# A change to a kernel

A Trainium2 kernel in raw Bass. Each change is traced through the code before it is run; then its result is given, and at the end why.

## The inputs

From the reference program:

~~~python
D_MODEL = 1024
BATCH = 1
SEQ = 512
DEPTH = 2
CHUNK = 64
RMS_EPS = 1e-6
SSM_GROUP = 16
SSM_WIDTH = D_MODEL // 4
SSM_GROUPS = SSM_WIDTH // SSM_GROUP
SSM_STATE = 64
GMLP_HEADS = 4
GMLP_HEAD_DIM = 64
GMLP_WIDTH = GMLP_HEADS * GMLP_HEAD_DIM
GMLP_BLOCK = 128
ATT_HEADS = 8
ATT_HEAD_DIM = 64
ATT_WIDTH = ATT_HEADS * ATT_HEAD_DIM
KV_RANK = 128
IDX_HEADS = 4
IDX_DIM = 64
TOPK_MAX = 256
Q_BLOCK = 128
MIX_WIDTH = SSM_WIDTH + GMLP_WIDTH + ATT_WIDTH
IN_SIZES = (SSM_WIDTH, GMLP_WIDTH, GMLP_WIDTH, ATT_WIDTH, KV_RANK, IDX_HEADS * IDX_DIM, IDX_DIM, IDX_HEADS)
IN_WIDTH = sum(IN_SIZES)
IN_SPLITS = [sum(IN_SIZES[:i + 1]) for i in range(len(IN_SIZES) - 1)]
PEER_HEADS = 8
PEER_KEY_DIM = 128
PEER_N_KEYS = 128
PEER_N_EXPERTS = PEER_N_KEYS * PEER_N_KEYS
PEER_TOPK = 16
PEER_TOKEN_BLOCK = 128
kernel_name = "hybrid_s5_gmlp_dsa_peer_adaln"
~~~

The reference program's inputs, by name, type and shape:

~~~text
x: float32 [1, 512, 1024]
c: float32 [1, 1024]
norm1_g: float32 [2, 1024]
norm2_g: float32 [2, 1024]
w_mod: float32 [2, 1024, 6144]
b_mod: float32 [2, 6144]
w_in: float32 [2, 1024, 1732]
ssm_a_re_log: float32 [2, 16, 64]
ssm_a_im: float32 [2, 16, 64]
ssm_b_re: float32 [2, 16, 64, 16]
ssm_b_im: float32 [2, 16, 64, 16]
ssm_c_re: float32 [2, 16, 16, 64]
ssm_c_im: float32 [2, 16, 16, 64]
ssm_d: float32 [2, 256]
ssm_log_dt: float32 [2, 16]
ssm_w_glu: float32 [2, 256, 256]
ssm_b_glu: float32 [2, 256]
gmlp_w_sp: float32 [2, 4, 128, 128]
gmlp_b_sp: float32 [2, 4, 128]
kv_norm_g: float32 [2, 128]
w_uk: float32 [2, 8, 64, 128]
w_uv: float32 [2, 8, 128, 64]
w_out: float32 [2, 1024, 1024]
peer_w_q: float32 [2, 1024, 1024]
peer_k1: float32 [2, 128, 64]
peer_k2: float32 [2, 128, 64]
peer_u: float32 [2, 16384, 1024]
peer_v: float32 [2, 16384, 1024]
final_g: float32 [1024]
~~~

## The kernel

This version passes the check below. Parts that the changes do not touch are left out, as marked.

~~~python
import math
from contextlib import ExitStack
import concourse.bass as bass
from concourse import mybir
F32 = mybir.dt.float32
I32 = mybir.dt.int32
U32 = mybir.dt.uint32
ALU = mybir.AluOpType
ACT = mybir.ActivationFunctionType
AXX = mybir.AxisListType.X
D = 1024
T = 128
SEQ = 512
NB = SEQ // T
DEPTH = 2
KT = D // 128
EPS = 1e-6
IN_W = 1732
AH, AHD, RANK = 8, 64, 128
IH = 4
TOPK = 128
PH, PK, NKEY = 8, 16, 128
HK = PH * PK
NEXP = NKEY * NKEY
NR = 8
GB = 4
NBAT = HK // GB
AHEAD = NR // GB
NEG = -1e30
GONE = -3e38
GELU_A, GELU_S = 0.044715, math.sqrt(2.0 / math.pi)
C_V, C_Q, C_CKV, C_QI, C_KI, C_WI = 512, 768, 1280, 1408, 1664, 1728
GROUPS = [(0, 512), (512, 512), (1024, 512), (1536, IN_W - 1536)]
SHIFT1, SCALE1, GATE1, SHIFT2, SCALE2, GATE2 = range(6)
NAMES = """x_in ss1 h_ready hT_ps hT_sb proj_ps proj_sb ki_cached bu_ps bu_used prods y_ps glu_in glu_th
yg_ready z_ps z_th vn_ready ckvn_ready g_ps mix_ready ckvT_ps ckv_cached sc_ps relu_sb qa_ps qa_sb
lg_ps lg_used nmax exp_done p_ready pt_ps pt_sb o_ps o_sb yc_ps yc_sb out_ps x1_ready ss2 h2_ready
h2T_ps h2T_sb pq_ps pq_sb s_ps top_ready gexp routed chain act_pre act_th w_ready diag_ready dots
mixed xn_ready x_stored x1_loaded x1_saved cc_exp crep_ready e_ready e_ps mod_ps mod_added params c_loaded w_l0 w_l1
gain_in state_re debug""".split()
def build(nc, A, out, debug=None):
    ctx = ExitStack()
    with ctx:
        def sb(name, cols, dt=F32, rows=128):
            return ctx.enter_context(nc.sbuf_tensor(name, [rows, cols], dt))
        def ps(name, cols):
            return ctx.enter_context(nc.psum_tensor(name, [128, cols], F32))
# ... lines 48 to 78 left out
        py = ps("py", D)
        pj = [ps("pj0", 512), ps("pj1", 512)]
        pw = ps("pw", 4 * 512)
        x_mid = nc.dram_tensor("x_mid", [SEQ, D], F32, kind="Internal").ap()
        x_mix = nc.dram_tensor("x_mix", [SEQ, D], F32, kind="Internal").ap()
        ux = A["peer_u"].rearrange("l e d -> (l e) d")
        vx = A["peer_v"].rearrange("l e d -> (l e) d")
        def col(i, n=1):
            return cols[:, i:i + n]
        SS1, RS1, SS2, RS2, B128, LIMP, PCOL, HALF, ODD = range(9)
        V5, R5, MU, DEN, NM, RD, WSC, DSK, BGH, CACT, EVEN = 9, 14, 19, 23, 31, 39, 47, 51, 53, 55, 63
        S = {n: ctx.enter_context(nc.semaphore(n)) for n in NAMES}
        nums = sorted(s.num for s in S.values())
        assert nums == list(range(nums[0], nums[0] + len(nums)))
        arrive = ctx.enter_context(nc.semaphore("arrive"))
        go = {e: ctx.enter_context(nc.semaphore("go_" + e)) for e in ("pool", "act", "pe", "dve")}
        landU = [ctx.enter_context(nc.semaphore(f"landU{i}")) for i in range(NR)]
        landV = [ctx.enter_context(nc.semaphore(f"landV{i}")) for i in range(NR)]
        consts = ctx.enter_context(nc.semaphore("consts"))
        LAND = 16 * HK // NR
        NPAR = 35
        def meet(eng, name):
            eng.drain().then_inc(arrive, 1)
            eng.wait_ge(go[name], 1)
            eng.sem_inc(go[name], -1)
        def legs(eng, leg):
            if debug:
                leg(0, 0, True, None, 0)
                if debug == "two":
                    leg(0, 1, True, None, 0)
                return
            leg(0, 0, True, None, 0)
            with eng.Fori(1, NB) as b:
                leg(0, b, True, (0, b - 1), (b - 1) * LAND)
            leg(1, 0, True, (0, NB - 1), (NB - 1) * LAND)
            with eng.Fori(1, NB) as b:
                leg(1, b, True, (1, b - 1), (b + (NB - 1)) * LAND)
            leg(1, 0, False, (1, NB - 1), (2 * NB - 1) * LAND)
        block = ctx.enter_context(nc.Block())
        def is_first(b):
            return isinstance(b, int) and b == 0
# ... lines 120 to 133 left out
                def rows(ring, land, src, j, freed, idx):
                    for k in range(j * GB, (j + 1) * GB):
                        if k >= NR and g is not None:
                            pool.wait_ge(freed, k - NR + 1)
                        pool.indirect_dma_start(
                            out=ring[k % NR][:, :], out_offset=None, in_=src,
                            in_offset=bass.IndirectOffsetOnAxis(ap=idx[:, k % HK:k % HK + 1], axis=0),
                        ).then_inc(land[k % NR], 16)
# ... lines 142 to 156 left out
        def _(a):
            def leg(l, b, mixers, g, before):
                done = [0]
                def gathered(n):
                    if g is None:
                        return
                    while done[0] < n:
                        j = done[0]
                        if j < NBAT:
                            a.wait_ge(S["act_pre"], j + 1)
                            a.activation(atmp[:, (j % 2) * GB:(j % 2 + 1) * GB], atmp[:, (j % 2) * GB:(j % 2 + 1) * GB],
                                         ACT.Tanh, scale=GELU_S).then_inc(S["act_th"], 1)
                        if j >= 1:
                            a.wait_ge(S["w_ready"], j)
                            for k in range((j - 1) * GB, j * GB):
                                if k >= GB:
                                    a.wait_ge(S["mixed"], k - GB + 1)
                                a.activation(diag[:, (k % GB) * 128:(k % GB + 1) * 128], ident[:, :], ACT.Copy,
                                             scale=wbat[:, k % (2 * GB):k % (2 * GB) + 1]).then_inc(S["diag_ready"], 1)
                        done[0] += 1
                def copy(dst, src, sem):
                    a.activation(dst, src, ACT.Copy).then_inc(S[sem], 1)
                if mixers:
# ... lines 180 to 184 left out
                        gathered(2)
                        a.wait_ge(S["mod_added"], 24)
                    a.activation(hh[:, :], xs[:, :], ACT.Square, accum_out=col(SS1)).then_inc(S["ss1"], 1)
                    gathered(3)
                    for n in range(2):
                        a.wait_ge(S["hT_ps"], n + 1)
                        copy(hT[:, n * 512:(n + 1) * 512], pj[n][:, :], "hT_sb")
                    for n in range(4):
                        a.wait_ge(S["proj_ps"], n + 1)
                        wide = 512 if n < 3 else 260
                        copy(pr[:, n * 512:n * 512 + wide], pj[n % 2][:, 0:wide], "proj_sb")
                        if n < 3:
                            gathered(4 + n)
                    copy(kiT_all[:, bass.ds(b * T, T)], pj[1][:, 128:256], "ki_cached")
                    gathered(8)
                    a.wait_ge(S["ckvT_ps"], 1)
                    copy(ckvT_all[:, bass.ds(b * T, T)], pj[1][:, 256:384], "ckv_cached")
                    copy(ckv_all[:, bass.ds(b * T, T)], wk[:, 1664:1792], "ckv_cached")
                    a.wait_ge(S["glu_in"], 1)
                    a.activation(wk[:, 256:512], wk[:, 256:512], ACT.Tanh, scale=GELU_S).then_inc(S["glu_th"], 1)
                    gathered(9)
                    a.wait_ge(S["z_ps"], 1)
                    for j in range(2):
                        a.activation(wk[:, 512 + j * 128:640 + j * 128], pj[0][:, 256 + j * 128:384 + j * 128], ACT.Tanh,
# ... lines 209 to 214 left out
                        a.wait_ge(S["qa_ps"], n + 1)
                        a.activation(hh[:, n * 512:(n + 1) * 512], pj[n][:, :], ACT.Copy,
                                     scale=AHD ** -0.5).then_inc(S["qa_sb"], 1)
                    gathered(16)
                    def evac_p(h):
                        a.wait_ge(S["pt_ps"], h + 1)
                        if h >= 2:
                            a.wait_ge(S["o_ps"], h - 1)
                        copy(hT[:, (h % 2) * 512:(h % 2 + 1) * 512], pj[h % 2][:, :], "pt_sb")
                        if h in (3, 7):
                            a.wait_ge(S["o_ps"], h + 1)
                            if h == 3:
                                a.wait_ge(S["mix_ready"], 2)
                            copy(pr[:, (h // 4) * 512:(h // 4 + 1) * 512], pw[:, 1024:1536], "o_sb")
                    for h in range(AH):
# ... lines 230 to 233 left out
                                     ACT.Exp, bias=col(NM + h), accum_out=col(DEN + h)).then_inc(S["exp_done"], 1)
                        if h >= 1:
                            evac_p(h - 1)
                        gathered(16 + h // 2)
                    evac_p(AH - 1)
                    a.wait_ge(S["yc_ps"], 1)
                    copy(mixT[:, 512:1024], pw[:, 1536:2048], "yc_sb")
                    gathered(20)
                    a.wait_ge(S["x1_ready"], 2)
                    gathered(21)
                    a.activation(wk[:, 1024:2048], xs[:, :], ACT.Square, accum_out=col(SS2)).then_inc(S["ss2"], 1)
                    gathered(23)
                    for n in range(2):
                        a.wait_ge(S["h2T_ps"], n + 1)
                        copy(hT[:, n * 512:(n + 1) * 512], pj[n][:, :], "h2T_sb")
                    for n in range(2):
                        a.wait_ge(S["pq_ps"], n + 1)
                        copy(pr[:, n * 512:(n + 1) * 512], pj[n][:, :], "pq_sb")
                        if n == 0:
                            gathered(24)
                    gathered(29)
                    a.wait_ge(S["top_ready"], 1)
                    a.activation(gate_w[:, :], gate_w[:, :], ACT.Exp).then_inc(S["gexp"], 1)
                gathered(NBAT + 1)
# ... lines 258 to 260 left out
        def _(t):
            t.wait_ge(consts, 9)
            def leg(l, b, mixers, g, before):
                done = [0]
                def gathered(n):
                    if g is None:
                        return
                    while done[0] < n:
                        j = done[0]
                        if j >= 1:
                            for k in range((j - 1) * GB, j * GB):
                                t.wait_ge(S["diag_ready"], k + 1)
                                t.wait_ge(landV[k % NR], before + 16 * (k // NR + 1))
                                for c in range(2):
                                    mm = t.matmul(py[:, c * 512:(c + 1) * 512], diag[:, (k % GB) * 128:(k % GB + 1) * 128],
                                                  ringV[k % NR][:, c * 512:(c + 1) * 512], start=k == 0, stop=k == HK - 1)
                                mm.then_inc(S["mixed"], 1)
                        done[0] += 1
                def turn(dst, src, last=None):
                    m = t.transpose(dst, src, ident[:, :])
                    if last:
                        m.then_inc(S[last], 1)
                wn = [0]
                def weights():
                    n = wn[0]
                    wn[0] += 1
                    t.wait_ge(S[f"w_l{n % 2}"], 16 * (n // 2 + 1))
                    return wring[n % 2]
                if mixers:
# ... lines 290 to 315 left out
                    def across(dst, wt, gc, c0, width, last=None):
                        for k in range(KT):
                            mm = t.matmul(dst, wt[:, k * gc + c0:k * gc + c0 + width], hT[:, k * 128:(k + 1) * 128],
                                          start=k == 0, stop=k == KT - 1)
                        return mm
                    def along(dst, wt, gc, c0, width):
                        for k in range(KT):
                            mm = t.matmul(dst, hT[:, k * 128:(k + 1) * 128], wt[:, k * gc + c0:k * gc + c0 + width],
                                          start=k == 0, stop=k == KT - 1)
                        return mm
                    wt = weights()
                    for f in range(4):
                        mm = across(pj[0][:, f * 128:(f + 1) * 128], wt, 512, f * 128, 128)
                    mm.then_inc(S["proj_ps"], 1)
                    gathered(3)
                    wt = weights()
                    along(pj[1][:, 0:256], wt, 512, 0, 256)
                    for f in range(2):
# ... lines 334 to 340 left out
                                              BB[32 * q:32 * q + 32, j * 128:(j + 1) * 128],
                                              pr[32 * q:32 * q + 32, j * 128:(j + 1) * 128], start=True, stop=True)
                    mm.then_inc(S["bu_ps"], 1)
                    gathered(4)
                    wt = weights()
                    for f in range(2):
                        across(pj[0][:, f * 128:(f + 1) * 128], wt, 512, f * 128, 128)
                    along(pj[0][:, 256:384], wt, 512, 256, 128)
                    across(pj[0][:, 384:512], wt, 512, 384, 128).then_inc(S["proj_ps"], 1)
                    gathered(5)
                    wt = weights()
                    gc = GROUPS[3][1]
                    t.wait_ge(S["proj_sb"], 2)
                    across(pj[1][:, 0:128], wt, gc, 0, 128)
                    across(pj[1][0:64, 128:256], wt, gc, 128, 64)
                    across(pj[1][64:128, 128:256], wt, gc, 128, 64)
                    along(pj[1][:, 256:260], wt, gc, 192, 4).then_inc(S["proj_ps"], 1)
                    gathered(6)
                    t.wait_ge(S["prods"], 1)
                    t.wait_ge(S["proj_sb"], 3)
                    for j in range(2):
# ... lines 362 to 365 left out
                            for i, (C, at) in enumerate(((CCre, 0), (nCre, 2048), (nCim, 1024), (nCim, 3072))):
                                mm = t.matmul(dst, C[:, cs], wk[:, at + m * 128:at + (m + 1) * 128], start=i == 0, stop=i == 3)
                    mm.then_inc(S["y_ps"], 1)
                    gathered(7)
                    t.wait_ge(S["vn_ready"], 1)
                    t.wait_ge(S["ki_cached"], 1)
                    for h in range(4):
# ... lines 373 to 376 left out
                    t.wait_ge(S["ckvn_ready"], 1)
                    t.wait_ge(S["mix_ready"], 1)
                    turn(pj[1][:, 256:384], wk[:, 1664:1792], "ckvT_ps")
                    gathered(8)
                    t.wait_ge(S["yg_ready"], 1)
                    for jo in range(2):
                        for ji in range(2):
# ... lines 384 to 398 left out
                            mm = t.matmul(pj[n][:, i * 128:(i + 1) * 128], wuk[64 * n:64 * n + 64, i * 128:(i + 1) * 128],
                                          pr[64 * n:64 * n + 64, at:at + 128], start=True, stop=True)
                        mm.then_inc(S["qa_ps"], 1)
                    gathered(15)
                    t.wait_ge(S["relu_sb"], 4)
                    t.wait_ge(S["qa_sb"], 2)
                    def logits(h):
                        if h >= 2:
                            t.wait_ge(S["lg_used"], h - 1)
                        q = hh[:, (h % 2) * 512 + (h // 2) * 128:(h % 2) * 512 + (h // 2 + 1) * 128]
                        t.matmul(pw[:, (h % 2) * 512:(h % 2 + 1) * 512], q, ckvT_all[:, :],
                                 start=True, stop=True).then_inc(S["lg_ps"], 1)
                    def values(h):
                        t.wait_ge(S["p_ready"], h + 1)
                        if h >= 2:
                            t.wait_ge(S["pt_sb"], h - 1)
                        for s in range(4):
                            turn(pj[h % 2][:, s * 128:(s + 1) * 128], wk[:, 3072 + (h % 2) * 512 + s * 128:3200 + (h % 2) * 512 + s * 128],
                                 "pt_ps" if s == 3 else None)
                        t.wait_ge(S["pt_sb"], h + 1)
                        if h == 4:
                            t.wait_ge(S["o_sb"], 1)
                        for s in range(4):
                            mm = t.matmul(pw[:, 1024 + (h % 4) * 128:1152 + (h % 4) * 128], ckv_all[:, s * 128:(s + 1) * 128],
                                          hT[:, (h % 2) * 512 + s * 128:(h % 2) * 512 + (s + 1) * 128], start=s == 0, stop=s == 3)
                        mm.then_inc(S["o_ps"], 1)
                    for h in range(AH):
                        logits(h)
                        if h >= 1:
                            values(h - 1)
                        gathered(15 + h // 2)
                    values(AH - 1)
                    t.wait_ge(S["o_sb"], 2)
                    for h in range(AH):
                        mm = t.matmul(pw[64 * (h % 2):64 * (h % 2) + 64, 1536 + (h // 2) * 128:1664 + (h // 2) * 128],
                                      wuv[:, h * 64:(h + 1) * 64], pr[:, h * 128:(h + 1) * 128], start=True, stop=True)
                    mm.then_inc(S["yc_ps"], 1)
                    gathered(19)
                    t.wait_ge(S["yc_sb"], 1)
                    for n in range(2):
                        wt = weights()
                        for k in range(KT):
                            mm = t.matmul(pj[n][:, :], mixT[:, k * 128:(k + 1) * 128], wt[:, k * 512:(k + 1) * 512],
                                          start=k == 0, stop=k == KT - 1)
                        mm.then_inc(S["out_ps"], 1)
                    gathered(22)
                    t.wait_ge(S["h2_ready"], 1)
                    for k in range(KT):
                        turn(pj[k // 4][:, (k % 4) * 128:(k % 4 + 1) * 128], hh[:, k * 128:(k + 1) * 128],
                             "h2T_ps" if k % 4 == 3 else None)
                    t.wait_ge(S["h2T_sb"], 2)
                    for n in range(2):
                        wt = weights()
                        for f in range(4):
                            mm = across(pj[n][:, f * 128:(f + 1) * 128], wt, 512, f * 128, 128)
                        mm.then_inc(S["pq_ps"], 1)
                        if n == 0:
                            gathered(23)
                    t.wait_ge(S["pq_sb"], 2)
                    for half in range(2):
                        for f in range(PH):
                            mm = t.matmul(pw[:, (half * 8 + f) * 128:(half * 8 + f + 1) * 128], pr[64 * half:64 * half + 64, f * 128:(f + 1) * 128],
                                          kT[64 * half:64 * half + 64, :], start=True, stop=True)
                    mm.then_inc(S["s_ps"], 1)
                    gathered(28)
                gathered(NBAT + 1)
                meet(t, "pe")
            legs(t, leg)
        @block.vector
        def _(v):
# ... lines 469 to 479 left out
            def leg(l, b, mixers, g, before):
                done, chained = [0], [0]
                def link(ins):
                    chained[0] += 1
                    ins.then_inc(S["chain"], 1)
                    v.wait_ge(S["chain"], chained[0])
                def note(ins):
                    chained[0] += 1
                    ins.then_inc(S["chain"], 1)
                def settled():
                    v.wait_ge(S["chain"], chained[0])
                def weigh(j):
                    v.wait_ge(S["act_th"], j + 1)
                    s = slice((j % 2) * GB, (j % 2 + 1) * GB)
                    link(v.scalar_tensor_tensor(wbat[:, s], atmp[:, s], 1.0, abat[:, s], ALU.add, ALU.mult))
                    v.tensor_tensor(wbat[:, s], wbat[:, s], gate_g[:, j * GB:(j + 1) * GB], ALU.mult).then_inc(S["w_ready"], 1)
                def gathered(n):
                    if g is None:
                        return
                    while done[0] < n:
                        j = done[0]
                        if j < NBAT:
                            s = slice((j % 2) * GB, (j % 2 + 1) * GB)
                            for k in range(j * GB, (j + 1) * GB):
                                v.wait_ge(landU[k % NR], before + 16 * (k // NR + 1))
                                c = k % (2 * GB)
                                v.tensor_tensor_reduce(out=ringU[k % NR][:, :], in0=ringU[k % NR][:, :], in1=h2g[:, :],
                                                       scale=1.0, scalar=0.0, op0=ALU.mult, op1=ALU.add,
                                                       accum_out=abat[:, c:c + 1]).then_inc(S["dots"], 1)
                            v.wait_ge(S["dots"], (j + 1) * GB)
                            link(v.tensor_tensor(atmp[:, s], abat[:, s], abat[:, s], ALU.mult))
                            link(v.tensor_scalar(atmp[:, s], atmp[:, s], GELU_A, 1.0, ALU.mult, ALU.add))
                            v.tensor_tensor(atmp[:, s], atmp[:, s], abat[:, s], ALU.mult).then_inc(S["act_pre"], 1)
                        if j >= 1:
                            if j >= 3:
                                v.wait_ge(S["diag_ready"], (j - 2) * GB)
                            weigh(j - 1)
                        done[0] += 1
                def rsqrt(dst, src, bits):
                    tmp = bits.bitcast(F32)
                    link(v.tensor_scalar(bits, src.bitcast(I32), 1, None, ALU.logical_shift_right))
                    link(v.tensor_scalar(dst.bitcast(I32), bits, -1.0, float(0x5f3759df), ALU.mult, ALU.add))
                    for _ in range(3):
                        link(v.tensor_tensor(tmp, dst, dst, ALU.mult))
                        link(v.tensor_tensor(tmp, tmp, src, ALU.mult))
                        link(v.tensor_scalar(tmp, tmp, -0.5, 1.5, ALU.mult, ALU.add))
                        link(v.tensor_tensor(dst, dst, tmp, ALU.mult))
                def sm8(i):
                    return sm[:, i * 8:(i + 1) * 8]
# ... lines 529 to 629 left out
                    def by8(x):
                        return x.unsqueeze(2).broadcast_to([128, 8, 16])
                    def v3(x):
                        return x.rearrange("p (m h) -> p m h", m=8)
# ... lines 634 to 681 left out
                def mod(i, c0=0, n=D):
                    return modb[:, i * D + c0:i * D + c0 + n]
                def normed(ss, rs, scale, shift, ready):
                    link(v.tensor_scalar(col(ss), col(ss), 1.0 / D, EPS, ALU.mult, ALU.add))
                    rsqrt(col(rs), col(ss), it[:, 2:3])
                    link(v.scalar_tensor_tensor(hh[:, :], xs[:, :], col(rs), mod(scale), ALU.mult, ALU.mult))
                    v.tensor_tensor(hh[:, :], hh[:, :], mod(shift), ALU.add).then_inc(S[ready], 1)
                def mixer():
# ... lines 690 to 694 left out
                    gathered(1)
                    v.wait_ge(S["ss1"], 1)
                    normed(SS1, RS1, SCALE1, SHIFT1, "h_ready")
                    gathered(5)
                    v.wait_ge(S["bu_ps"], 1)
                    pq = pw[:, :].rearrange("p (q r x) -> p q r x", q=4, r=2)
                    bre, bim = pq[:, :, 0, :], pq[:, :, 1, :]
                    def q4(x):
                        return x.rearrange("p (q x) -> p q x", q=4)
                    t1, t2, t3, t4 = (wk[:, i * D:(i + 1) * D] for i in range(4))
                    cosq, sinq = q4(cosT[:, :]), q4(sinT[:, :])
# ... lines 706 to 710 left out
                    note(v.tensor_tensor(t1, t1, t2, ALU.add))
                    v.wait_ge(S["bu_used"], 1)
                    link(v.tensor_tensor(t3, t3, t4, ALU.subtract))
                    gathered(6)
                    for m in range(8):
                        ms = slice(m * 128, (m + 1) * 128)
                        mg = m8[:, m:m + 1].broadcast_to([128, 128])
                        note(v.tensor_tensor_scan(t2[:, ms], mg, t1[:, ms], state[:, m:m + 1], ALU.mult, ALU.add))
                        note(v.tensor_tensor_scan(t4[:, ms], mg, t3[:, ms], state[:, 8 + m:9 + m], ALU.mult, ALU.add))
                    settled()
                    gathered(7)
                    note(v.tensor_tensor(t1, t2, cosT[:, :], ALU.mult))
                    note(v.tensor_tensor(t3, t4, sinT[:, :], ALU.mult))
                    settled()
                    note(v.tensor_tensor(t2, t2, sinT[:, :], ALU.mult))
                    link(v.tensor_tensor(t4, t4, cosT[:, :], ALU.mult))
                    def last(x):
                        return x.rearrange("p (m t) -> p m t", m=8)[:, :, T - 1]
# ... lines 729 to 733 left out
                    def h4(x):
                        return x.rearrange("p (h d) -> p h d", h=4)
                    def bc4(x):
                        return x.unsqueeze(2).broadcast_to([128, 4, 64])
# ... lines 738 to 747 left out
                    rsqrt(col(R5, 5), col(V5, 5), it[:, 3:8])
                    v.tensor_tensor(h4(vc), h4(vc), bc4(col(R5, 4)), ALU.mult).then_inc(S["vn_ready"], 1)
                    v.scalar_tensor_tensor(wk[:, 1664:1792], ckv, col(R5 + 4), kvg[:, :], ALU.mult, ALU.mult).then_inc(S["ckvn_ready"], 1)
                    gathered(8)
                    v.wait_ge(S["g_ps"], 1)
                    v.tensor_tensor(mixT[:, 256:512], pj[1][:, 0:256], pr[:, 256:512], ALU.mult).then_inc(S["mix_ready"], 1)
                    y, yt = wk[:, 0:256], wk[:, 256:512]
# ... lines 755 to 761 left out
                    v.wait_ge(S["glu_th"], 1)
                    link(v.scalar_tensor_tensor(y, yt, 1.0, y, ALU.add, ALU.mult))
                    v.tensor_scalar(y, y, 0.5, None, ALU.mult).then_inc(S["yg_ready"], 1)
                    gathered(9)
                    v.wait_ge(S["z_th"], 2)
                    link(v.scalar_tensor_tensor(yt, wk[:, 512:768], 1.0, y, ALU.add, ALU.mult))
                    v.tensor_scalar(mixT[:, 0:256], yt, 0.5, None, ALU.mult).then_inc(S["mix_ready"], 1)
# ... lines 769 to 779 left out
                        link(v.scalar_tensor_tensor(sc, wk[:, 2048 + h * 512:2560 + h * 512], col(WSC + h), sc, ALU.mult, ALU.add))
                    link(v.tensor_tensor(sc, sc, am, ALU.add))
                    link(v.tensor_tensor(nd, am, nd, ALU.add))
                    gathered(10)
                    for r in range(TOPK // 8):
                        link(v.max(val[:, 0:8], sc))
                        link(v.match_replace(sc, val[:, 0:8], sc, GONE))
                        gathered(10 + (r + 1) * 6 // 16)
                    link(v.tensor_scalar(D_, sc, -2e38, NEG, ALU.is_gt, ALU.mult))
                    link(v.tensor_tensor(D_, D_, nd, ALU.add))
                    def scale_p(h):
                        v.wait_ge(S["exp_done"], h + 1)
                        link(v.reciprocal(col(RD + h), col(DEN + h)))
                        P = wk[:, 3072 + (h % 2) * 512:3584 + (h % 2) * 512]
                        v.tensor_scalar(P, P, col(RD + h), None, ALU.mult).then_inc(S["p_ready"], 1)
                    for h in range(AH):
# ... lines 796 to 798 left out
                        L = wk[:, 2048 + (h % 2) * 512:2560 + (h % 2) * 512]
# ... lines 800 to 802 left out
                        v.tensor_reduce(col(NM + h), L, AXX, ALU.max, negate=True).then_inc(S["nmax"], 1)
                        if h >= 1:
                            scale_p(h - 1)
                        gathered(16 + h // 2)
                    scale_p(AH - 1)
                    gathered(20)
                    for n in range(2):
                        v.wait_ge(S["out_ps"], n + 1)
                        ns = slice(n * 512, (n + 1) * 512)
                        link(v.tensor_tensor(wk[:, ns], pj[n][:, :], mod(GATE1, n * 512, 512), ALU.mult))
                        v.tensor_tensor(xs[:, ns], xs[:, ns], wk[:, ns], ALU.add).then_inc(S["x1_ready"], 1)
                    v.wait_ge(S["x1_ready"], 2)
                    gathered(21)
                    v.wait_ge(S["ss2"], 1)
                    normed(SS2, RS2, SCALE2, SHIFT2, "h2_ready")
                    gathered(24)
                    v.wait_ge(S["s_ps"], 1)
                    s16 = pw[:, :].rearrange("p (f n) -> p f n", f=16)
                    r16 = wk[:, 2048:4096].rearrange("p (f n) -> p f n", f=16)
# ... lines 822 to 826 left out
                    for f in range(16):
                        note(v.max_index(i16[:, f, 0:8], v16[:, f, 0:8], s16[:, f, :]))
                        note(v.match_replace(r16[:, f, :], v16[:, f, 0:8], s16[:, f, :], GONE))
                        if f % 8 == 7:
                            gathered(25 + f // 8)
                    settled()
                    for f in range(16):
                        note(v.max(v16[:, f, 8:16], r16[:, f, :]))
                    settled()
                    for f in range(16):
                        note(v.max_index(i16[:, f, 8:16], v16[:, f, 8:16], r16[:, f, :]))
                    settled()
                    gathered(27)
                    cand = wk[:, 0:2048].rearrange("p (h a b) -> p h a b", h=8, a=16)
                    va = val[:, 0:128].unsqueeze(2).broadcast_to([128, 128, 16]).rearrange("p (h a) b -> p h a b", h=8)
                    vb2 = val[:, 128:256].rearrange("p (h b) -> p h b", h=8).unsqueeze(2).broadcast_to([128, 8, 16, 16])
# ... lines 843 to 853 left out
                        note(v.max_index(cp8[:, h, 0:8], cv8[:, h, 0:8], c8[:, h, :]))
                        note(v.match_replace(d8[:, h, :], cv8[:, h, 0:8], c8[:, h, :], GONE))
                    settled()
                    gathered(28)
                    for h in range(PH):
                        note(v.max(cv8[:, h, 8:16], d8[:, h, :]))
                    settled()
                    for h in range(PH):
                        note(v.max_index(cp8[:, h, 8:16], cv8[:, h, 8:16], d8[:, h, :]))
                    settled()
                    gathered(29)
                    gw8 = gate_w[:, :].rearrange("p (h k) -> p h k", h=8)
                    v.tensor_tensor(gw8, cv8, cv8[:, :, 0:1].broadcast_to([128, 8, 16]), ALU.subtract).then_inc(S["top_ready"], 1)
                    pa, pb = hT[:, 768:896].bitcast(I32), hT[:, 896:1024].bitcast(I32)
# ... lines 868 to 879 left out
                    for src, half, dst in ((af, 0, e1), (bf, 1, e2)):
                        link(v.tensor_tensor(eq, src.unsqueeze(2).broadcast_to([128, 128, 16]),
                                             iota16[:, :].unsqueeze(1).broadcast_to([128, 128, 16]), ALU.is_equal))
                        keys = ixf[:, half * 128:(half + 1) * 128].rearrange("p (h a) -> p h a", h=8)
                        link(v.tensor_tensor(eq4, eq4, keys.unsqueeze(2).broadcast_to([128, 8, 16, 16]), ALU.mult))
                        link(v.tensor_reduce(dst, eq, AXX, ALU.add))
                        gathered(30)
                    link(v.tensor_scalar(e1, e1, float(NKEY), float(l * NEXP), ALU.mult, ALU.add))
                    link(v.tensor_tensor(e1, e1, e2, ALU.add))
                    link(v.tensor_copy(idx_w[:, :], e1))
# ... lines 890 to 924 left out
            def bcast(row, n=128):
                return row.partition_broadcast(n)
# ... lines 927 to 930 left out
                def weights(src, c0, width):
                    n = wn[0]
                    wn[0] += 1
                    if n >= 2:
                        sem, count = users[n - 2]
                        sp.wait_ge(S[sem], count)
                    sp.dma_start(wring[n % 2][:, 0:KT * width].rearrange("p (k c) -> p k c", k=KT),
                                 src.rearrange("(k p) c -> p k c", p=128)[:, :, c0:c0 + width]).then_inc(S[f"w_l{n % 2}"], 16)
                def par(dst, src):
                    sp.dma_start(dst, src, allow_slow_non_contiguous=True).then_inc(S["params"], 16)
                    npar[0] += 1
# ... lines 942 to 1015 left out
_INS = ["x", "c", "norm1_g", "norm2_g", "w_mod", "b_mod", "w_in", "ssm_a_re_log", "ssm_a_im", "ssm_b_re",
# ... lines 1017 to 1019 left out
DEBUG = None
def kernel(**inputs):
# ... lines 1022 to 1026 left out
    for name in _INS:
        a = np.ascontiguousarray(inputs[name])
        arrays[f"in_{name}"] = a
        A[name] = nc.dram_tensor(f"in_{name}", a.shape, mybir.dt.from_np(a.dtype), kind="ExternalInput").ap()
    out = nc.dram_tensor("out", (1, SEQ, D), F32, kind="ExternalOutput").ap()
# ... lines 1032 to 1035 left out
~~~

## The check

Each version is built for the chip and then run in the instruction-level simulator with its race detector on. The run must end, and the outputs must be finite and agree with the reference within bounds. A version can fail by a data race, a semaphore race, a deadlock, NaN or inf, wrong values, a read of memory that it has not written, or a refusal by the build. The simulator fills memory that was never written with NaN and refuses most reads of bytes that still belong to an earlier tile.

## Change 1, to the kernel above

~~~diff
--- before.py
+++ after.py
@@ -32,6 +32,15 @@
 C_V, C_Q, C_CKV, C_QI, C_KI, C_WI = 512, 768, 1280, 1408, 1664, 1728
 GROUPS = [(0, 512), (512, 512), (1024, 512), (1536, IN_W - 1536)]
 SHIFT1, SCALE1, GATE1, SHIFT2, SCALE2, GATE2 = range(6)
+PACE = {
+    "start": [3], "projected": [4, 5, 6, 7], "states": [8], "gated": [9],
+    "picked": [10 + (r + 1) * 6 // 16 for r in range(16)],
+    "heads": [16 + (3 * h + 1) // 4 for h in range(8)],
+    "values": [22], "x1": [23], "h2": [24], "queries": [25],
+    "routing": [26, 27, 28, 28, 29, 30],
+}
+def upto(stage, i=0):
+    return PACE[stage][i]
 NAMES = """x_in ss1 h_ready hT_ps hT_sb proj_ps proj_sb ki_cached bu_ps bu_used prods y_ps glu_in glu_th
 yg_ready z_ps z_th vn_ready ckvn_ready g_ps mix_ready ckvT_ps ckv_cached sc_ps relu_sb qa_ps qa_sb
 lg_ps lg_used nmax exp_done p_ready pt_ps pt_sb o_ps o_sb yc_ps yc_sb out_ps x1_ready ss2 h2_ready
@@ -185,7 +194,7 @@
                         gathered(2)
                         a.wait_ge(S["mod_added"], 24)
                     a.activation(hh[:, :], xs[:, :], ACT.Square, accum_out=col(SS1)).then_inc(S["ss1"], 1)
-                    gathered(3)
+                    gathered(upto("start"))
                     for n in range(2):
                         a.wait_ge(S["hT_ps"], n + 1)
                         copy(hT[:, n * 512:(n + 1) * 512], pj[n][:, :], "hT_sb")
@@ -194,15 +203,15 @@
                         wide = 512 if n < 3 else 260
                         copy(pr[:, n * 512:n * 512 + wide], pj[n % 2][:, 0:wide], "proj_sb")
                         if n < 3:
-                            gathered(4 + n)
+                            gathered(upto("projected", n))
                     copy(kiT_all[:, bass.ds(b * T, T)], pj[1][:, 128:256], "ki_cached")
-                    gathered(8)
+                    gathered(upto("states"))
                     a.wait_ge(S["ckvT_ps"], 1)
                     copy(ckvT_all[:, bass.ds(b * T, T)], pj[1][:, 256:384], "ckv_cached")
                     copy(ckv_all[:, bass.ds(b * T, T)], wk[:, 1664:1792], "ckv_cached")
                     a.wait_ge(S["glu_in"], 1)
                     a.activation(wk[:, 256:512], wk[:, 256:512], ACT.Tanh, scale=GELU_S).then_inc(S["glu_th"], 1)
-                    gathered(9)
+                    gathered(upto("gated"))
                     a.wait_ge(S["z_ps"], 1)
                     for j in range(2):
                         a.activation(wk[:, 512 + j * 128:640 + j * 128], pj[0][:, 256 + j * 128:384 + j * 128], ACT.Tanh,
@@ -215,7 +224,7 @@
                         a.wait_ge(S["qa_ps"], n + 1)
                         a.activation(hh[:, n * 512:(n + 1) * 512], pj[n][:, :], ACT.Copy,
                                      scale=AHD ** -0.5).then_inc(S["qa_sb"], 1)
-                    gathered(16)
+                    gathered(upto("picked", 15))
                     def evac_p(h):
                         a.wait_ge(S["pt_ps"], h + 1)
                         if h >= 2:
@@ -234,15 +243,15 @@
                                      ACT.Exp, bias=col(NM + h), accum_out=col(DEN + h)).then_inc(S["exp_done"], 1)
                         if h >= 1:
                             evac_p(h - 1)
-                        gathered(16 + h // 2)
+                        gathered(upto("heads", h))
                     evac_p(AH - 1)
                     a.wait_ge(S["yc_ps"], 1)
                     copy(mixT[:, 512:1024], pw[:, 1536:2048], "yc_sb")
-                    gathered(20)
+                    gathered(upto("values"))
                     a.wait_ge(S["x1_ready"], 2)
-                    gathered(21)
+                    gathered(upto("x1"))
                     a.activation(wk[:, 1024:2048], xs[:, :], ACT.Square, accum_out=col(SS2)).then_inc(S["ss2"], 1)
-                    gathered(23)
+                    gathered(upto("h2"))
                     for n in range(2):
                         a.wait_ge(S["h2T_ps"], n + 1)
                         copy(hT[:, n * 512:(n + 1) * 512], pj[n][:, :], "h2T_sb")
@@ -250,8 +259,8 @@
                         a.wait_ge(S["pq_ps"], n + 1)
                         copy(pr[:, n * 512:(n + 1) * 512], pj[n][:, :], "pq_sb")
                         if n == 0:
-                            gathered(24)
-                    gathered(29)
+                            gathered(upto("queries"))
+                    gathered(upto("routing", 4))
                     a.wait_ge(S["top_ready"], 1)
                     a.activation(gate_w[:, :], gate_w[:, :], ACT.Exp).then_inc(S["gexp"], 1)
                 gathered(NBAT + 1)
@@ -327,7 +336,7 @@
                     for f in range(4):
                         mm = across(pj[0][:, f * 128:(f + 1) * 128], wt, 512, f * 128, 128)
                     mm.then_inc(S["proj_ps"], 1)
-                    gathered(3)
+                    gathered(upto("projected", 0) - 1)
                     wt = weights()
                     along(pj[1][:, 0:256], wt, 512, 0, 256)
                     for f in range(2):
@@ -341,13 +350,13 @@
                                               BB[32 * q:32 * q + 32, j * 128:(j + 1) * 128],
                                               pr[32 * q:32 * q + 32, j * 128:(j + 1) * 128], start=True, stop=True)
                     mm.then_inc(S["bu_ps"], 1)
-                    gathered(4)
+                    gathered(upto("projected", 1) - 1)
                     wt = weights()
                     for f in range(2):
                         across(pj[0][:, f * 128:(f + 1) * 128], wt, 512, f * 128, 128)
                     along(pj[0][:, 256:384], wt, 512, 256, 128)
                     across(pj[0][:, 384:512], wt, 512, 384, 128).then_inc(S["proj_ps"], 1)
-                    gathered(5)
+                    gathered(upto("projected", 2) - 1)
                     wt = weights()
                     gc = GROUPS[3][1]
                     t.wait_ge(S["proj_sb"], 2)
@@ -355,7 +364,7 @@
                     across(pj[1][0:64, 128:256], wt, gc, 128, 64)
                     across(pj[1][64:128, 128:256], wt, gc, 128, 64)
                     along(pj[1][:, 256:260], wt, gc, 192, 4).then_inc(S["proj_ps"], 1)
-                    gathered(6)
+                    gathered(upto("projected", 3) - 1)
                     t.wait_ge(S["prods"], 1)
                     t.wait_ge(S["proj_sb"], 3)
                     for j in range(2):
@@ -366,7 +375,7 @@
                             for i, (C, at) in enumerate(((CCre, 0), (nCre, 2048), (nCim, 1024), (nCim, 3072))):
                                 mm = t.matmul(dst, C[:, cs], wk[:, at + m * 128:at + (m + 1) * 128], start=i == 0, stop=i == 3)
                     mm.then_inc(S["y_ps"], 1)
-                    gathered(7)
+                    gathered(upto("states") - 1)
                     t.wait_ge(S["vn_ready"], 1)
                     t.wait_ge(S["ki_cached"], 1)
                     for h in range(4):
@@ -377,7 +386,7 @@
                     t.wait_ge(S["ckvn_ready"], 1)
                     t.wait_ge(S["mix_ready"], 1)
                     turn(pj[1][:, 256:384], wk[:, 1664:1792], "ckvT_ps")
-                    gathered(8)
+                    gathered(upto("gated") - 1)
                     t.wait_ge(S["yg_ready"], 1)
                     for jo in range(2):
                         for ji in range(2):
@@ -399,7 +408,7 @@
                             mm = t.matmul(pj[n][:, i * 128:(i + 1) * 128], wuk[64 * n:64 * n + 64, i * 128:(i + 1) * 128],
                                           pr[64 * n:64 * n + 64, at:at + 128], start=True, stop=True)
                         mm.then_inc(S["qa_ps"], 1)
-                    gathered(15)
+                    gathered(upto("picked", 15) - 1)
                     t.wait_ge(S["relu_sb"], 4)
                     t.wait_ge(S["qa_sb"], 2)
                     def logits(h):
@@ -426,14 +435,14 @@
                         logits(h)
                         if h >= 1:
                             values(h - 1)
-                        gathered(15 + h // 2)
+                        gathered(upto("heads", h) - 1)
                     values(AH - 1)
                     t.wait_ge(S["o_sb"], 2)
                     for h in range(AH):
                         mm = t.matmul(pw[64 * (h % 2):64 * (h % 2) + 64, 1536 + (h // 2) * 128:1664 + (h // 2) * 128],
                                       wuv[:, h * 64:(h + 1) * 64], pr[:, h * 128:(h + 1) * 128], start=True, stop=True)
                     mm.then_inc(S["yc_ps"], 1)
-                    gathered(19)
+                    gathered(upto("values") - 1)
                     t.wait_ge(S["yc_sb"], 1)
                     for n in range(2):
                         wt = weights()
@@ -441,7 +450,7 @@
                             mm = t.matmul(pj[n][:, :], mixT[:, k * 128:(k + 1) * 128], wt[:, k * 512:(k + 1) * 512],
                                           start=k == 0, stop=k == KT - 1)
                         mm.then_inc(S["out_ps"], 1)
-                    gathered(22)
+                    gathered(upto("h2") - 1)
                     t.wait_ge(S["h2_ready"], 1)
                     for k in range(KT):
                         turn(pj[k // 4][:, (k % 4) * 128:(k % 4 + 1) * 128], hh[:, k * 128:(k + 1) * 128],
@@ -453,14 +462,14 @@
                             mm = across(pj[n][:, f * 128:(f + 1) * 128], wt, 512, f * 128, 128)
                         mm.then_inc(S["pq_ps"], 1)
                         if n == 0:
-                            gathered(23)
+                            gathered(upto("queries") - 1)
                     t.wait_ge(S["pq_sb"], 2)
                     for half in range(2):
                         for f in range(PH):
                             mm = t.matmul(pw[:, (half * 8 + f) * 128:(half * 8 + f + 1) * 128], pr[64 * half:64 * half + 64, f * 128:(f + 1) * 128],
                                           kT[64 * half:64 * half + 64, :], start=True, stop=True)
                     mm.then_inc(S["s_ps"], 1)
-                    gathered(28)
+                    gathered(upto("routing", 4) - 1)
                 gathered(NBAT + 1)
                 meet(t, "pe")
             legs(t, leg)
@@ -695,7 +704,7 @@
                     gathered(1)
                     v.wait_ge(S["ss1"], 1)
                     normed(SS1, RS1, SCALE1, SHIFT1, "h_ready")
-                    gathered(5)
+                    gathered(upto("projected", 1))
                     v.wait_ge(S["bu_ps"], 1)
                     pq = pw[:, :].rearrange("p (q r x) -> p q r x", q=4, r=2)
                     bre, bim = pq[:, :, 0, :], pq[:, :, 1, :]
@@ -711,14 +720,14 @@
                     note(v.tensor_tensor(t1, t1, t2, ALU.add))
                     v.wait_ge(S["bu_used"], 1)
                     link(v.tensor_tensor(t3, t3, t4, ALU.subtract))
-                    gathered(6)
+                    gathered(upto("projected", 2))
                     for m in range(8):
                         ms = slice(m * 128, (m + 1) * 128)
                         mg = m8[:, m:m + 1].broadcast_to([128, 128])
                         note(v.tensor_tensor_scan(t2[:, ms], mg, t1[:, ms], state[:, m:m + 1], ALU.mult, ALU.add))
                         note(v.tensor_tensor_scan(t4[:, ms], mg, t3[:, ms], state[:, 8 + m:9 + m], ALU.mult, ALU.add))
                     settled()
-                    gathered(7)
+                    gathered(upto("projected", 3))
                     note(v.tensor_tensor(t1, t2, cosT[:, :], ALU.mult))
                     note(v.tensor_tensor(t3, t4, sinT[:, :], ALU.mult))
                     settled()
@@ -748,7 +757,7 @@
                     rsqrt(col(R5, 5), col(V5, 5), it[:, 3:8])
                     v.tensor_tensor(h4(vc), h4(vc), bc4(col(R5, 4)), ALU.mult).then_inc(S["vn_ready"], 1)
                     v.scalar_tensor_tensor(wk[:, 1664:1792], ckv, col(R5 + 4), kvg[:, :], ALU.mult, ALU.mult).then_inc(S["ckvn_ready"], 1)
-                    gathered(8)
+                    gathered(upto("states"))
                     v.wait_ge(S["g_ps"], 1)
                     v.tensor_tensor(mixT[:, 256:512], pj[1][:, 0:256], pr[:, 256:512], ALU.mult).then_inc(S["mix_ready"], 1)
                     y, yt = wk[:, 0:256], wk[:, 256:512]
@@ -762,7 +771,7 @@
                     v.wait_ge(S["glu_th"], 1)
                     link(v.scalar_tensor_tensor(y, yt, 1.0, y, ALU.add, ALU.mult))
                     v.tensor_scalar(y, y, 0.5, None, ALU.mult).then_inc(S["yg_ready"], 1)
-                    gathered(9)
+                    gathered(upto("gated"))
                     v.wait_ge(S["z_th"], 2)
                     link(v.scalar_tensor_tensor(yt, wk[:, 512:768], 1.0, y, ALU.add, ALU.mult))
                     v.tensor_scalar(mixT[:, 0:256], yt, 0.5, None, ALU.mult).then_inc(S["mix_ready"], 1)
@@ -780,11 +789,11 @@
                         link(v.scalar_tensor_tensor(sc, wk[:, 2048 + h * 512:2560 + h * 512], col(WSC + h), sc, ALU.mult, ALU.add))
                     link(v.tensor_tensor(sc, sc, am, ALU.add))
                     link(v.tensor_tensor(nd, am, nd, ALU.add))
-                    gathered(10)
+                    gathered(upto("gated") + 1)
                     for r in range(TOPK // 8):
                         link(v.max(val[:, 0:8], sc))
                         link(v.match_replace(sc, val[:, 0:8], sc, GONE))
-                        gathered(10 + (r + 1) * 6 // 16)
+                        gathered(upto("picked", r))
                     link(v.tensor_scalar(D_, sc, -2e38, NEG, ALU.is_gt, ALU.mult))
                     link(v.tensor_tensor(D_, D_, nd, ALU.add))
                     def scale_p(h):
@@ -803,19 +812,19 @@
                         v.tensor_reduce(col(NM + h), L, AXX, ALU.max, negate=True).then_inc(S["nmax"], 1)
                         if h >= 1:
                             scale_p(h - 1)
-                        gathered(16 + h // 2)
+                        gathered(upto("heads", h))
                     scale_p(AH - 1)
-                    gathered(20)
+                    gathered(upto("values"))
                     for n in range(2):
                         v.wait_ge(S["out_ps"], n + 1)
                         ns = slice(n * 512, (n + 1) * 512)
                         link(v.tensor_tensor(wk[:, ns], pj[n][:, :], mod(GATE1, n * 512, 512), ALU.mult))
                         v.tensor_tensor(xs[:, ns], xs[:, ns], wk[:, ns], ALU.add).then_inc(S["x1_ready"], 1)
                     v.wait_ge(S["x1_ready"], 2)
-                    gathered(21)
+                    gathered(upto("x1"))
                     v.wait_ge(S["ss2"], 1)
                     normed(SS2, RS2, SCALE2, SHIFT2, "h2_ready")
-                    gathered(24)
+                    gathered(upto("h2"))
                     v.wait_ge(S["s_ps"], 1)
                     s16 = pw[:, :].rearrange("p (f n) -> p f n", f=16)
                     r16 = wk[:, 2048:4096].rearrange("p (f n) -> p f n", f=16)
@@ -828,7 +837,7 @@
                         note(v.max_index(i16[:, f, 0:8], v16[:, f, 0:8], s16[:, f, :]))
                         note(v.match_replace(r16[:, f, :], v16[:, f, 0:8], s16[:, f, :], GONE))
                         if f % 8 == 7:
-                            gathered(25 + f // 8)
+                            gathered(upto("routing", f // 8))
                     settled()
                     for f in range(16):
                         note(v.max(v16[:, f, 8:16], r16[:, f, :]))
@@ -836,7 +845,7 @@
                     for f in range(16):
                         note(v.max_index(i16[:, f, 8:16], v16[:, f, 8:16], r16[:, f, :]))
                     settled()
-                    gathered(27)
+                    gathered(upto("routing", 2))
                     cand = wk[:, 0:2048].rearrange("p (h a b) -> p h a b", h=8, a=16)
                     va = val[:, 0:128].unsqueeze(2).broadcast_to([128, 128, 16]).rearrange("p (h a) b -> p h a b", h=8)
                     vb2 = val[:, 128:256].rearrange("p (h b) -> p h b", h=8).unsqueeze(2).broadcast_to([128, 8, 16, 16])
@@ -854,14 +863,14 @@
                         note(v.max_index(cp8[:, h, 0:8], cv8[:, h, 0:8], c8[:, h, :]))
                         note(v.match_replace(d8[:, h, :], cv8[:, h, 0:8], c8[:, h, :], GONE))
                     settled()
-                    gathered(28)
+                    gathered(upto("routing", 3))
                     for h in range(PH):
                         note(v.max(cv8[:, h, 8:16], d8[:, h, :]))
                     settled()
                     for h in range(PH):
                         note(v.max_index(cp8[:, h, 8:16], cv8[:, h, 8:16], d8[:, h, :]))
                     settled()
-                    gathered(29)
+                    gathered(upto("routing", 4))
                     gw8 = gate_w[:, :].rearrange("p (h k) -> p h k", h=8)
                     v.tensor_tensor(gw8, cv8, cv8[:, :, 0:1].broadcast_to([128, 8, 16]), ALU.subtract).then_inc(S["top_ready"], 1)
                     pa, pb = hT[:, 768:896].bitcast(I32), hT[:, 896:1024].bitcast(I32)
@@ -883,7 +892,7 @@
                         keys = ixf[:, half * 128:(half + 1) * 128].rearrange("p (h a) -> p h a", h=8)
                         link(v.tensor_tensor(eq4, eq4, keys.unsqueeze(2).broadcast_to([128, 8, 16, 16]), ALU.mult))
                         link(v.tensor_reduce(dst, eq, AXX, ALU.add))
-                        gathered(30)
+                        gathered(upto("routing", 5))
                     link(v.tensor_scalar(e1, e1, float(NKEY), float(l * NEXP), ALU.mult, ALU.add))
                     link(v.tensor_tensor(e1, e1, e2, ALU.add))
                     link(v.tensor_copy(idx_w[:, :], e1))
~~~

### Trace

1. Hunks, in order.
 - Top: adds `PACE` and `upto`, plain Python integers with no buffer or semaphore.
 - Scalar engine: `gathered` targets become 3; 4, 5, 6; 8; 9; 16; heads; 22; 23; 24; 25; 29. Old ones were 3; 4, 5, 6; 8; 9; 16; `16 + h // 2`; 20; 21; 23; 24; 29.
 - Tensor engine: targets become 3, 4, 5, 6, 7, 8, 15; heads minus one; 21; 23; 24; 28. Old ones were 3 to 8, 15; `15 + h // 2`; 19; 22; 23; 28.
 - Vector engine: 5, 6, 7, 8, 9, 10, the picked list, heads, 22, 23, 24, 26, 27, 28, 28, 29, 30. Old ones: same up to picked, then `16 + h // 2`, 20, 21, 24, 25, 26, 27, 28, 29, 30.
 - Semaphores reached by the moved batches: act_pre, act_th, w_ready, diag_ready, mixed, dots, chain, landU, landV. Buffers: atmp, abat, wbat, diag, ringU, ringV, py, and h2g, gate_g, ident, which are only read. No new instruction is added.

2. The heads table. `(3 * h + 1) // 4` for h = 0..7 gives 0, 1, 1, 2, 3, 4, 4, 5, so heads are 16, 17, 17, 18, 19, 20, 20, 21. The picked list is the old expression evaluated, ending at 16. NBAT is 32, so every target stays below `gathered(NBAT + 1)` = 33, and targets never decrease on one engine. Indices used: projected up to 3, picked up to 15, heads up to 7, routing up to 5; all exist.

3. What a batch step needs, with `gathered(n)` running steps 0..n-1.
 - Vector step j: landU for batch j; act_th j (scalar step j-1); diag_ready (j-2)*4 (scalar step j-2). It gives act_pre j+1 and w_ready j.
 - Scalar step j: `a.wait_ge(S["act_pre"], j + 1)`, then w_ready j, then mixed up to (j-1)*4 (tensor step j-1). It gives act_th j+1 and diag_ready 4j.
 - Tensor step j: diag_ready 4j (scalar step j) and landV for batch j-1.
 - The gather loop order is left out. Its printed waits are dots and mixed of row k-7, two batches back.

4. Can moving steps make a data race? The guards lie inside the step. diag slot k%4 is rewritten after mixed k-3; wbat halves after diag_ready (j-2)*4; atmp and abat halves are reused after `weigh(j-2)`, whose first write is linked on chain. Ring rows are reused after dots or mixed k-7. None depends on the stage where a step sits. py, diag and the rings are not among the mixer operands printed near the moved calls. That suspicion closes.

5. Do heads block? At head h = 1 the vector engine does `nmax`, then `scale_p(0)`, then `gathered(17)`. The scalar engine does exp 1, `evac_p(0)`, `gathered(17)`; the tensor engine does `values(0)`, then `gathered(16)`. `values(0)` needs p_ready 1, issued before the vector gather, and pt_sb 1, issued before the scalar gather. Scalar step 16 needs act_pre 17 (vector step 16), w_ready 16 and tensor step 15, all at the same stage. At h = 4 targets are 19, 19, 18 and at h = 7 they are 21, 21, 20, with the same alignment. `evac_p(3)` runs at h = 4 and waits o_ps 4 from `values(3)`, ahead of that tensor gather. No cycle appears here.

6. Values and x1 stages. The tensor engine issues yc_ps, then `gathered(21)`: step 20 needs diag_ready 80 from scalar step 20, already inside heads(7) = 21. The scalar engine then copies yc_sb and runs step 21, needing act_pre 22 (vector `gathered(22)`, after `scale_p(7)`) and tensor step 20. Both are available. The vector engine next takes out_ps, gives x1_ready 2, and runs step 22, needing act_th 22 from scalar step 21. Scalar step 22 needs act_pre 23 and tensor step 21, which lies in tensor `gathered(23)` after out_ps. Tensor step 22 needs scalar step 22, which precedes Square. Closed.

7. The h2 stage. The scalar engine issues ss2, then `gathered(24)`: step 23 waits act_pre 24. The vector engine waits ss2, issues h2_ready, then runs `gathered(24)`, whose step 23 gives act_pre 24 and w_ready 23. Scalar step 23 also needs tensor step 22, finished in `gathered(23)` before the h2_ready wait. So the raise from 23 to 24 on the scalar engine is matched by the vector engine's 24. Counts now: vector 24 steps, act_pre 24; scalar 24; tensor 23.

8. The queries stage. Does any vector target equal 25 here? The scalar code is:
 `copy(pr[:, n * 512:(n + 1) * 512], pj[n][:, :], "pq_sb")`, then `if n == 0: gathered(upto("queries"))`.
 With queries = 25 it runs step 24 between the two copies. Step 24 begins with act_pre >= 25.
 The vector engine after `gathered(upto("h2"))` = 24 goes directly to `v.wait_ge(S["s_ps"], 1)`. Its step 24, the one that raises act_pre to 25, lies in `gathered(upto("routing", f // 8))` = 26 at f = 7, past that wait.
 s_ps is raised by the tensor engine only after `t.wait_ge(S["pq_sb"], 2)`. The second pq_sb increment is the n = 1 copy on the scalar engine, which follows step 24.
 The tensor engine itself passes: `gathered(24)` runs step 23 on diag_ready 92, given by scalar step 23. It issues the second pq_ps and stops at pq_sb 2, which holds 1.

9. Could something open that ring? The old scalar target was 24, equal to the vector's 24, so step 24 was not demanded there. act_pre is incremented in the printed code only by vector step j. In leg (0, 0) `g` is None and `gathered` returns at once, so no increment carries into leg (0, 1), whatever the left-out reset does. DEBUG is None, so `Fori(1, NB)` runs, and its first trip has mixers True and g = (0, 0). act_pre is exactly 24. The scalar queue is FIFO, as the Trainium skill states on its PSUM page, and the n = 1 copy is also queued behind that wait in the same stream.

10. Remaining places. Routing targets 26, 27, 28, 28, 29, 30 on the vector engine would ask for scalar step 24 onward; scalar `gathered(29)` follows the n = 1 copy, and top_ready follows vector 29. They would align, but they are not reached in that leg.

11. Weighing. No race, illegal operand or unwritten read was found in the moved steps. The ring in step 8 is certain on every schedule: scalar waits act_pre 25, vector waits s_ps 1, tensor waits pq_sb 2. The forecast is a deadlock in the first trip of the first loop, at the query projections.

Verdict before the run: it deadlocks (chance of passing: 2 in 100).

### Result

The version deadlocked.

~~~text
DeadlockException: Deadlock detected!
simulate(): machine quiescent with 53 timeline(s) still parked — deadlock:
  core 0 I-11980: parked on SemWait { wait: SyncWait { sync_type: semaphore, id: 146, ant_name: Some("s_ps"), wait_mode: sem_ge_imm, wait_value: Some(1), wait_reg: None }, receive_overhead_ns: 7 }
  core 0 I-16052: parked on SemWait { wait: SyncWait { sync_type: semaphore, id: 149, ant_name: Some("routed"), wait_mode: sem_ge_imm, wait_value: Some(1), wait_reg: None }, receive_overhead_ns: 0 }
  core 0 I-4644: parked on SemWait { wait: SyncWait { sync_type: semaphore, id: 151, ant_name: Some("act_pre"), wait_mode: sem_ge_imm, wait_value: Some(25), wait_reg: None }, receive_overhead_ns: 8 }
[cut]
~~~

## Trying a fix

Step 8 found this fault. I-4644 is the scalar engine's wait for act_pre 25 at the queries stage; I-11980 is the vector engine's for s_ps 1. The message is cut before any pq_sb wait. Batch step 24 must run on the vector engine before s_ps; lowering queries would undo the new pace.

~~~diff
--- before.py
+++ after.py
@@ -826,4 +826,5 @@
                     normed(SS2, RS2, SCALE2, SHIFT2, "h2_ready")
                     gathered(upto("h2"))
+                    gathered(upto("queries"))
                     v.wait_ge(S["s_ps"], 1)
                     s16 = pw[:, :].rearrange("p (f n) -> p f n", f=16)
~~~

Vector step 24 needs act_th 24 and diag_ready 88, both given by scalar steps before the query copies, and gives act_pre 25 (ahead of those two waits) and w_ready 24. Scalar step 24 also needs mixed 92 from tensor step 23, which runs ahead of the second projection. The new risk is landU for batch 24, since the gather order is left out; even a wait for mixed 92 there would be met. Buffer guards are unchanged, so a pass is likely. Chance of passing: 93 in 100.

The patched version passed the check.

The run confirms that the ring is gone and no second fault shows; a chip was not tried. The vector call cures it and adds no wait; it moves the waits of step 24 ahead of the one for `s_ps`. Two phrases overreach. "must run on the vector engine before s_ps" holds only while the scalar call sits ahead of the second copy; moved past the second, it would also open the ring, untested. "would undo the new pace": `"queries": [24]` takes back that one stage. The landU remark rests on the left-out gather order; the pass shows only that the wait was met in this run.

## Why change 1 failed

The rule is the code's: a wait whose only increment sits behind it in a ring never opens. Before the change the scalar call asked for 24 steps, no more than the vector engine had run by then. The Trainium skill's page on hangs lists unsatisfiable semaphore waits as a cause, so a chip would hang too (not run).

The trace in hindsight. Step 8 decided it, with step 7's count of 24 vector steps and step 9's finding that nothing else in the printed code raises `act_pre`. Step 3 misnames one wait: the printed gather loop waits on `freed`, whose arguments are left out, for a count of k-7, which is row k-8. The shown part of the message names neither the `pq_sb` wait nor the leg, so step 11's first loop trip rests on the code: in leg (0, 0) `g` is None. Step 3 set aside the left-out gather loop; the ring does not depend on it. Steps 5 and 6, which found no ring at the heads, values and x1 stages, and step 10, which expected routing to align, agree with the patched version, which passes with those targets unchanged.

To carry over. When a table retimes interleaved work on several engines, count for each stage the steps the producer has run before its next wait; where the consumer's step j needs the producer's step j, as scalar step j needs act_pre j+1, a consumer's target above that count deadlocks if that wait needs the consumer's later work.
